# A change to a kernel

A Trainium2 kernel in raw Bass. Each change is traced through the code before it is run; then its result is given, and at the end why.

## The inputs

From the reference program:

~~~python
D_MODEL = 1024
BATCH = 1
SEQ = 256
DEPTH = 2
HEAD_DIM = 64
ROT_DIM = HEAD_DIM // 4
ROPE_THETA = 500000.0
NORM_EPS = 1e-6
MIX_WIDTH = D_MODEL
S5_WIDTH = MIX_WIDTH // 2
S5_GROUP = 16
S5_GROUPS = S5_WIDTH // S5_GROUP
S5_STATE = 64
MOBA_WIDTH = MIX_WIDTH - S5_WIDTH
MOBA_HEADS = MOBA_WIDTH // HEAD_DIM
MOBA_BLOCK = 256
MOBA_TOPK = 3
MOBA_QCHUNK = 32
EVEN_SPLITS = (S5_WIDTH, MOBA_WIDTH, MOBA_WIDTH, MOBA_WIDTH)
EVEN_PROJ = sum(EVEN_SPLITS)
RWKV_WIDTH = MIX_WIDTH // 2
RWKV_HEADS = RWKV_WIDTH // HEAD_DIM
RWKV_W_LORA = 64
RWKV_A_LORA = 64
RWKV_G_LORA = 128
RWKV_GN_EPS = 64e-5
RWKV_SPLITS = (RWKV_WIDTH, RWKV_WIDTH, RWKV_WIDTH, RWKV_W_LORA, RWKV_A_LORA, RWKV_G_LORA)
RWKV_PROJ = sum(RWKV_SPLITS)
DSA_WIDTH = MIX_WIDTH - RWKV_WIDTH
DSA_HEADS = DSA_WIDTH // HEAD_DIM
DSA_IDX_HEADS = 4
DSA_IDX_DIM = HEAD_DIM
DSA_TOPK = 256
DSA_QBLOCK = 128
DSA_SPLITS = (DSA_WIDTH, HEAD_DIM, HEAD_DIM, DSA_IDX_HEADS * DSA_IDX_DIM, DSA_IDX_DIM, DSA_IDX_HEADS)
~~~

The reference program's inputs, by name, type and shape:

~~~text
x: float32 [1, 256, 1024]
e_norm_mix: float32 [1, 1024]
e_w_in: float32 [1, 1024, 2048]
s5_a_re: float32 [1, 32, 64]
s5_a_im: float32 [1, 32, 64]
s5_log_dt: float32 [1, 32]
s5_b_re: float32 [1, 32, 64, 16]
s5_b_im: float32 [1, 32, 64, 16]
s5_c_re: float32 [1, 32, 16, 64]
s5_c_im: float32 [1, 32, 16, 64]
s5_d: float32 [1, 512]
s5_glu_w: float32 [1, 512, 512]
s5_glu_b: float32 [1, 512]
e_w_out: float32 [1, 1024, 1024]
e_norm_ffn: float32 [1, 1024]
ffn_w_gate: float32 [1, 1024, 2816]
ffn_w_up: float32 [1, 1024, 2816]
ffn_w_down: float32 [1, 2816, 1024]
o_norm_mix: float32 [1, 1024]
o_w_in: float32 [1, 1024, 2756]
rwkv_mu: float32 [1, 1792]
rwkv_w0: float32 [1, 512]
rwkv_w_up: float32 [1, 64, 512]
rwkv_a0: float32 [1, 512]
rwkv_a_up: float32 [1, 64, 512]
rwkv_g_up: float32 [1, 128, 512]
rwkv_k_k: float32 [1, 512]
rwkv_k_a: float32 [1, 512]
rwkv_r_k: float32 [1, 8, 64]
rwkv_ln_w: float32 [1, 512]
rwkv_ln_b: float32 [1, 512]
o_w_out: float32 [1, 1024, 1024]
o_norm_ffn: float32 [1, 1024]
moe_router: float32 [1, 1024, 8]
moe_w_gate: float32 [1, 8, 1024, 3584]
moe_w_up: float32 [1, 8, 1024, 3584]
moe_w_down: float32 [1, 8, 3584, 1024]
final_norm: float32 [1024]
~~~

## The kernel

This version passes the check below. Parts that the changes do not touch are left out, as marked.

~~~python
import math
from contextlib import ExitStack
import numpy as np
import concourse.bass as bass
from concourse import mybir
D, T, P = 1024, 256, 128
KD, NT = D // P, T // P
HD, HEADS = 64, 8
MW = HEADS * HD
KM = MW // P
G5, C5, N5 = 32, 16, 64
R5, LC = G5 // 2, 4
N4 = T // LC
FFN, FFE, NE = 2816, 3584, 8
FB = 512
# ... lines 16 to 19 left out
CAP = 96
# ... lines 21 to 26 left out
PAIR_SLOTS = 3
# ... lines 28 to 41 left out
def constants():
# ... lines 43 to 47 left out
    out["ones"] = np.ones((P, P), f)
# ... lines 49 to 52 left out
    out["time"] = np.broadcast_to(np.arange(T, dtype=f), (P, T)).copy()
# ... lines 54 to 71 left out
    out["earlier"] = (r < c).astype(f)
# ... lines 73 to 75 left out
    cos, sin = np.ones((P, T), f), np.zeros((P, T), f)
# ... lines 77 to 116 left out
def trunk(nc, a, consts_dram, out):
    f32, i32 = mybir.dt.float32, mybir.dt.int32
    ALU, ACT, AX = mybir.AluOpType, mybir.ActivationFunctionType, mybir.AxisListType.X
    ADD, SUB, MUL = ALU.add, ALU.subtract, ALU.mult
    v, act_, pe_ = nc.vector, nc.scalar, nc.tensor
# ... lines 122 to 125 left out
    def sem(name):
        if name not in sems:
            sems[name] = ctx.enter_context(nc.semaphore(name))
        return sems[name]
    STEPS = {"s5_prep": ["s5_raw", "pcol_first", "s5_angle", "s5p_ready", "s5_turns", "s5_powers", "s5_b", "u_scaled", "s5_gt",
                         "frac_ready", "h_ready", "s5_states", "out_hi0", "out_hi1", "glu_raw"],
             "s5_turned": ["s5_raw_T", "c_T", "K_done"],
             "s5_pool": ["s5_zero"],
# ... lines 134 to 140 stand in the diff
        return sem(of), STEPS[of].index(name) + 1
    f32r = mybir.dt.float32r
    spans = [("ring", PAIR_SLOTS * KD * FB), ("ring2", (SLOTS - PAIR_SLOTS) * KD * FB), ("arena", ARENA), ("yT", KD * T)]
    with ExitStack() as views:
        ring_r, ring2_r, arena_r, yT_r = (views.enter_context(nc.sbuf_tensor(n + "_r", [P, w], f32r)) for n, w in spans)
    ring, ring2, arena, yT_flat = (sb(n, w) for n, w in spans)
    coff, ncon = const_layout()
    NHEAD, NFIRST = coff["time"][0], coff["perm"][0]
    con = sb("con", ncon)
    hT = sb("hT", KD * T)[:, :].rearrange("p (k t) -> p k t", k=KD)
    xnT = sb("xnT", KD * T)[:, :].rearrange("p (k t) -> p k t", k=KD)
    yT = yT_flat[:, :].rearrange("p (k t) -> p k t", k=KD)
    pcol = sb("pcol", NVEC)
    bank = [ctx.enter_context(nc.psum_tensor(f"bank{i}", [P, 512], f32)) for i in range(8)]
    def C(name):
        o, n = coff[name]
        return con[:, o:o + n]
# ... lines 158 to 168 left out
    L0, end = carve(arena, 0, [("uT", KM * T), ("qT", KM * T), ("kT", KM * T), ("V", NT * MW),
                               ("um", 4 * T), ("pT", 512), ("Hre", R5 * 5 * C5), ("Him", R5 * 5 * C5), ("G", R5 * P),
                               ("X", R5 * N4), ("w2", R5 * N4), ("pow", 2 * R5 * 5), ("prm", 8 * R5)])
    assert end <= ARENA, end
    free_slots = (5 - PAIR_SLOTS) * KD * FB
    pre, end = carve(ring2, free_slots, [("xtok", NT * D), ("small", 16 * P), ("vecs", P), ("tl", P), ("B", 512),
                                        ("Cn", 512), ("Bz", 2 * R5 * 32), ("GT", R5 * N4)])
    assert end <= (SLOTS - PAIR_SLOTS) * KD * FB
# ... lines 177 to 265 left out
    def flat(ap):
        return ap.rearrange("p a b -> p (a b)")
# ... lines 268 to 272 left out
    L1, end = carve(arena, 0, L1_LAYOUT)
# ... lines 274 to 276 left out
    sc, end = carve(ring, 0, [("lw", KM * T), ("L", KM * T), ("Em", KM * T), ("KK", KM * T), ("A", KM * T),
# ... lines 278 to 280 left out
    sc6, end = carve(ring2, (6 - PAIR_SLOTS) * KD * FB, [("Z", MW), ("U", MW), ("S", MW // 2), ("Slam", MW // 2), ("ya", MW),
# ... lines 282 to 306 left out
    MOE_LAYOUT = [("xtok", NT * D), ("htok", NT * D), ("xhi", NT * D), ("ht", 2 * FM), ("onehot", 2 * NT * CAP),
# ... lines 308 to 313 left out
    MO, end = carve(arena, 0, MOE_LAYOUT)
# ... lines 315 to 321 left out
    hsq = MO["xhi"].rearrange("p (k t) -> p k t", k=KD)
# ... lines 323 to 325 left out
    mtok = MO["xtok"].rearrange("p (t d) -> p t d", t=NT)
    htok = MO["htok"].rearrange("p (t d) -> p t d", t=NT)
    onehot = MO["onehot"][:, 0:NT * CAP].rearrange("p (t s) -> p t s", t=NT)
# ... lines 329 to 345 left out
    router = MO["router"].rearrange("p (k e) -> p k e", k=KD)
    lg, e1, e2, t16, sel, gate, rank = (MO[n].rearrange("p (t e) -> p t e", t=NT) for n in (
# ... lines 348 to 381 left out
    def _(sp):
# ... lines 383 to 452 left out
        sp.wait_ge(*step("work_ready"))
# ... lines 454 to 462 left out
    def _(pool):
        pl = nc.gpsimd
        chain = [0]
        def link(ins):
            chain[0] += 1
            ins.then_inc(sem("pool_chain"), 1)
            pool.wait_ge(sem("pool_chain"), chain[0])
# ... lines 470 to 473 left out
        for t in range(NT):
            for dst, src in ((Kh, shf[:, 4:8, :]), (Bh, Ag)):
                for ci in range(2):
                    c = 2 * t + ci
                    cs_ = slice(CHUNK * c, CHUNK * c + CHUNK)
                    pl.tensor_tensor(dst[:, :, cs_], src[:, :, cs_],
                                     lam[:, :, c:c + 1].to_broadcast([P, KM, CHUNK]), MUL).then_inc(
# ... lines 481 to 484 left out
            pl.tensor_tensor(mk, mk, pair_mask[:, None, :].to_broadcast([P, HEADS, P]), MUL).then_inc(
# ... lines 486 to 514 left out
    def _(act):
# ... lines 516 to 525 left out
        def link(ins):
            chain[0] += 1
            ins.then_inc(sem("act_chain"), 1)
            act.wait_ge(sem("act_chain"), chain[0])
        def norm(n, h_ready):
            for i in range(4):
                h_ready(i)
                act_.activation(flat(xnT[:, 2 * i:2 * i + 2, :]), flat(hT[:, 2 * i:2 * i + 2, :]),
                                ACT.Square).then_inc(sem("sq_done"), 1)
            act.wait_ge(sem("ss_done"), n + 1)
            act_.activation(rstd[:, :], ss_bank(n), ACT.Sqrt, scale=1.0 / D, bias=C("eps")).then_inc(
                sem("rms_done"), 1)
        act.wait_ge(*step("pcol_first"))
        for h in range(2):
            for i in (2 * h, 2 * h + 1):
                act.wait_ge(sem("x_T"), i + 1)
                act_.activation(flat(hT[:, 2 * i:2 * i + 2, :]), bank[1 + i][:, :], ACT.Copy).then_inc(sem("x_copied"), 1)
# ... lines 543 to 550 left out
        act_.activation(s5t["half"], prm[:, 5, :], ACT.Sin, scale=TWO_PI / 2).then_inc(step("s5_sin")[0], 1)
        for i in range(4):
            act_.activation(flat(xnT[:, 2 * i:2 * i + 2, :]), flat(hT[:, 2 * i:2 * i + 2, :]), ACT.Square).then_inc(
                sem("sq_done"), 1)
        act.wait_ge(sem("ss_done"), 1)
        act_.activation(rstd[:, :], ss_bank(0), ACT.Sqrt, scale=1.0 / D, bias=C("eps")).then_inc(sem("rms_done"), 1)
        act.wait_ge(sem("vecs_T"), 2)
        act_.activation(pcol[:, VECS[0][1]:NVEC], bank[6][:, VECS[0][1]:NVEC], ACT.Copy).then_inc(step("pcol_ready")[0], 1)
# ... lines 559 to 561 left out
        def decays():
# ... lines 563 to 565 left out
            act_.activation(d0[:, :, :, 1:N4], prm[:, 7, :].rearrange("p (a b) -> p b a", b=2)[:, :, :, None].to_broadcast(
                [P, 2, R5 // 2, N4 - 1]), ACT.Copy).then_inc(
# ... lines 568 to 576 left out
        def tables():
# ... lines 578 to 581 left out
            act_.activation(s5w["ct"], frac, ACT.Sin, scale=-TWO_PI, bias=C("half_pi")).then_inc(
                step("table_ready")[0], 1)
        def attention(u, base, p, pT, o_dst):
            if u >= 2:
                act.wait_ge(sem("pv_done"), base + u - 1)
                act_.activation(o_dst(u - 2), bank[7][:, 0:P], ACT.Copy).then_inc(sem("o_copied"), 1)
# ... lines 588 to 595 left out
            if 1 <= u <= UNITS:
                act.wait_ge(sem("pt_done"), base + u)
                n = 2 * P * (unit(u - 1, base)[1] + 1)
                act_.activation(pT[:, 0:n], bank[7][:, 0:n], ACT.Copy).then_inc(sem("pt_copied"), 1)
        p0 = att["p"].rearrange("p (b j n) -> p b j n", b=2, j=2)
        p_even = att0["p"].rearrange("p (b j n) -> p b j n", b=2, j=2)
        for what, i in plan:
            if what == "C":
                act.wait_ge(*step("c_T"))
                act_.activation(HP[0][:, :, 0:C5], bank[2][:, 0:T].rearrange("p (r c) -> p r c", c=C5), ACT.Copy)
                act_.activation(HP[1][:, :, 0:C5], bank[2][:, T:2 * T].rearrange("p (r c) -> p r c", c=C5), ACT.Copy,
                                scale=-1.0).then_inc(step("c_copied")[0], 1)
                decays()
                spread_b()
            elif what == "X":
                for h in range(2):
                    act.wait_ge(sem("X_done"), h + 1)
                    act_.activation(L0["X"][:, 512 * h:512 * h + 512], bank[3 + h][:, :], ACT.Copy).then_inc(
                        sem("X_copied"), 1)
            elif what == "G":
                for h in range(4):
                    act.wait_ge(sem("G_done"), h + 1)
                    act_.activation(L0["G"][:, 512 * h:512 * h + 512], bank[h % 2][:, :], ACT.Copy).then_inc(
                        sem("G_copied"), 1)
                tables()
            elif what == "K":
                act.wait_ge(*step("K_done"))
                for g in range(P // C5):
                    last = act_.activation(KB[:, :, :, g, :].rearrange("p k j c -> p (k j) c"),
                                           bank[4][:, 0:T].rearrange("p (x c) -> p x c", c=C5), ACT.Copy,
                                           scale=C("group")[:, g:g + 1])
                last.then_inc(step("kernel_ready")[0], 1)
            elif what == "y":
# ... lines 629 to 631 left out
                act_.activation(Y5[:, 8 * i:8 * i + 8, 1:N4], bank[3 * i][:, :].rearrange(
                    "p (r n) -> p r n", r=8)[:, :, 1:N4], ACT.Copy).then_inc(sem("Y5_copied"), 1)
            elif what == "v" and i == 1:
                act.wait_ge(sem("proj_done"), 6)
                act_.activation(V0[:, 1, :], bank[PROJ_BANK[5]][:, :], ACT.Copy).then_inc(sem("proj_copied"), 1)
            elif what == "proj":
# ... lines 638 to 640 left out
                act_.activation(dst, bank[PROJ_BANK[i]][:, :], ACT.Copy).then_inc(sem("proj_copied"), 1)
# ... lines 642 to 653 left out
        def split_hi(n, x):
# ... lines 655 to 659 left out
            act_.activation(pair(h, src.shape[1])[0], src, ACT.Copy).then_inc(sem("hi_done"), 1)
# ... lines 661 to 665 left out
        def raw_norm(m, gname, behind_two=None, behind_squares=None):
            for i in range(2):
                scaled_hi(m, gname, i)
            for i in range(4):
# ... lines 670 to 673 left out
                act_.activation(flat(xnT[:, 2 * i:2 * i + 2, :]), flat(hT[:, 2 * i:2 * i + 2, :]),
                                ACT.Square).then_inc(sem("sq_done"), 1)
# ... lines 676 to 678 left out
            act_.activation(rstd[:, :], ss_bank(m), ACT.Sqrt, scale=1.0 / D, bias=C("eps")).then_inc(
                sem("rms_done"), 1)
        def split_xn(m, i):
            act.wait_ge(sem("xn_done"), 2 * m + i + 1)
            act.wait_ge(sem("pair_used"), FIRST_HALF[m] + i + 1)
            act_.activation(flat(XHI[m][:, 4 * i:4 * i + 4, :]), flat(xnT[:, 4 * i:4 * i + 4, :]), ACT.Copy).then_inc(
# ... lines 685 to 688 left out
        act_.activation(ghi, L0["um"], ACT.Copy).then_inc(step("glu_hi")[0], 1)
# ... lines 690 to 695 left out
        for h in range(3, 2 * len(ffn_steps) + 3):
# ... lines 697 to 709 left out
            if kind == "up":
# ... lines 711 to 714 left out
                act_.activation(flat(hhi[:, (c + 1) % 2, 0:w]), hprod[:, 0:w * T], ACT.Copy).then_inc(sem("hhi_done"), 1)
# ... lines 716 to 725 left out
        def odd_copy(p):
# ... lines 727 to 731 left out
            act_.activation(raw[:, n % 2, :, 1:T + 1], b[:, :].rearrange("p (k t) -> p k t", k=2), ACT.Copy).then_inc(
# ... lines 733 to 750 left out
        for t in range(NT):
            act_.activation(Vd[:, t, :], bank[2][:, T * t + HD:T * t + 2 * HD], ACT.Copy)
            act_.activation(wi[:, t, :], bank[2][:, T * t + P + HD:T * t + P + HD + 4], ACT.Copy,
                            scale=4 ** -0.5 * HD ** -0.5).then_inc(sem("kv_copied"), 1)
# ... lines 755 to 762 left out
        for dst, name in ((L1["lnw"], "rwkv_ln_w"), (L1["lnb"], "rwkv_ln_b")):
            act.dma_start(dst, a[name][0:1, :].to_broadcast([P, MW])).then_inc(sem("lora_loaded"), 16)
# ... lines 765 to 774 left out
        act_.activation(flat(Em), flat(Lc), ACT.Exp, scale=-DECAY)
        act_.activation(flat(Lc), flat(Lc), ACT.Exp, scale=DECAY)
        act_.activation(flat(lw), flat(lw), ACT.Exp, scale=DECAY).then_inc(step("exps_done")[0], 1)
# ... lines 778 to 780 left out
        def kk_wide():
            act.wait_ge(*step("kk_inv"))
            act_.activation(sc["tmp"].rearrange("p (i d) -> p i d", d=HD),
                            L1["st8"][:, 0:16][:, :, None].to_broadcast([P, 16, HD]), ACT.Copy).then_inc(
                step("kk_wide")[0], 1)
        def sparse_copy():
            act.wait_ge(*step("sparse0_done"))
            act.wait_ge(sem("shifted"), 7)
            for b in range(2):
                last = act_.activation(sparse_out[:, 512 * b:512 * b + 512], bank[b][:, :], ACT.Copy)
# ... lines 791 to 797 left out
        def yc_copy(t):
            act.wait_ge(sem("yc_T"), t + 1)
            act_.activation(yT[:, 0:KM, t * P:t * P + P], bank[6][:, :].rearrange("p (k n) -> p k n", k=KM),
                            ACT.Copy).then_inc(sem("yc_copied"), 1)
        for t in range(NT):
            act.wait_ge(sem("A_done"), 3 * t + 3)
            for j in range(2):
                last = act_.activation(MK[:, :, j, :, :], bank[4 + j][:, :].rearrange("p (f m n) -> p f m n", f=KM, m=2),
                                       ACT.Copy)
# ... lines 807 to 809 left out
            for i, n in enumerate(("Vt", "Kt", "Bt", "At")):
                act.wait_ge(sem("tok_T"), 4 * t + i + 1)
                act_.activation(sc[n], bank[6 + i % 2][:, :], ACT.Copy).then_inc(sem("tok_copied"), 1)
# ... lines 813 to 815 left out
            act_.activation(sc["GV"], bank[0][:, :], ACT.Copy).then_inc(sem("GV_copied"), 1)
            act.wait_ge(sem("WT_done"), t + 1)
            act_.activation(WT[:, 1], bank[7][:, 0:T].rearrange("p (f n) -> p f n", f=KM), ACT.Copy).then_inc(
                sem("WT_copied"), 1)
            act.wait_ge(sem("gate_done"), t + 1)
            act_.activation(sc["gs"], bank[3][:, :], ACT.Copy)
            act_.activation(L1["bon"], bank[7][:, T:T + HEADS], ACT.Copy).then_inc(sem("gate_copied"), 1)
            for ci in range(2):
                c, R = 2 * t + ci, slice(CHUNK * ci, CHUNK * ci + CHUNK)
                act.wait_ge(*((sem("U_done"), c) if c else (sem("U0_done"), 1)))
                act_.activation(sc["U"][R, 0:T], Ubank[0][R, :], ACT.Copy).then_inc(sem("U_copied"), 1)
            act.wait_ge(sem("ya_done"), t + 1)
            act_.activation(sc["yb"], sc["ya"], ACT.Square).then_inc(sem("ya_squared"), 1)
            act.wait_ge(sem("gn_var"), t + 1)
            act_.activation(st8[:, 2, :], st8[:, 1, :], ACT.Sqrt, scale=1.0 / HD, bias=C("gn_eps")).then_inc(
                sem("gn_std"), 1)
        yc_copy(NT - 1)
        act.dma_start(router, a["moe_router"][0].rearrange("(k p) e -> p k e", p=P)).then_inc(
# ... lines 834 to 853 stand in the diff
                act_.activation(htok[:, t, 512 * i:512 * i + 512], bank[4 + 2 * t + i][:, :], ACT.Copy).then_inc(
                    sem("htok_copied"), 1)
        def gather_copy():
            for i, b in enumerate(GATHER_BANKS):
                last = act_.activation(xg[:, 2 * i:2 * i + 2, :],
                                       bank[b][:, 0:2 * CAP].rearrange("p (k s) -> p k s", k=2), ACT.Copy)
            last.then_inc(sem("xg_copied"), 1)
        def y_store(n):
            act.wait_ge(sem("Y_copied"), 2 * n + 1)
            act.wait_ge(sem("Y_side"), n)
            act.dma_start(rows_dram[(n - 1) * CAP:n * CAP, :], MO["Y"][0:CAP, :]).then_inc(sem("x_in_Y_out"), 16)
        def y_main(n):
            if not isinstance(n, int):
                act.wait_ge(sem("x_in_Y_out"), 16 * NE)
            elif n > 1:
                act.wait_ge(sem("x_in_Y_out"), 16 * n)
            else:
                act.wait_ge(sem("x_stored"), 32)
            act.wait_ge(sem("block_used"), NEB * n)
            act_.activation(*y_sides(2), ACT.Copy)
# ... lines 874 to 883 stand in the diff
        def run_item(it, peeled=False):
            if not peeled:
                y_main(it)
                if isinstance(it, int):
                    y_store(it)
            for j, (kind, c, x) in enumerate(expert_blocks):
                if kind == "gate" and x == halves(c) - 1:
# ... lines 891 to 900 left out
        act.wait_ge(*step("work_ready"))
# ... lines 902 to 906 left out
        act_.activation(MO["m12"][:, 14:15], C("eps"), ACT.Sqrt)
        for t in range(NT):
            act.wait_ge(sem("acc_final"), t + 1)
            link(act_.activation(MO["xtok"][:, t * D:t * D + D], htok[:, t, :], ACT.Square,
                                 accum_out=MO["m12"][:, 8 + t:9 + t]))
            act_.activation(MO["m12"][:, 10 + t:11 + t], MO["m12"][:, 8 + t:9 + t], ACT.Sqrt, scale=1.0 / D,
                            bias=C("eps")).then_inc(sem("final_rms"), 1)
    @block.vector
    def _(dve):
        chain = [0]
        def link(ins):
            chain[0] += 1
            ins.then_inc(sem("dve_chain"), 1)
            dve.wait_ge(sem("dve_chain"), chain[0])
        ar, ai, dts = small[0], small[1], small[2]
        dve.wait_ge(sem("s5_a_loaded"), 16 * 4)
        v.tensor_copy(small[3].rearrange("r (s p) -> r s p", s=2), dts[:, 0:2][:, :, None].to_broadcast([R5, 2, N5])).then_inc(
# ... lines 924 to 933 left out
        def scale_xn(gname):
            for k in range(KD):
                last = v.scalar_tensor_tensor(xnT[:, k, :], hT[:, k, :], col(gname, k), rstd[:, :], MUL, MUL)
                if k % 4 == 3:
                    last.then_inc(sem("xn_done"), 1)
# ... lines 939 to 1006 left out
        for i in range(4):
            last = v.tensor_tensor(xnT[:, 2 * i:2 * i + 2, :], yT[:, 2 * i:2 * i + 2, :],
                                   rstd[:, None, :].to_broadcast([P, 2, T]), MUL)
            if i % 2:
                last.then_inc(sem("xn_done"), 1)
# ... lines 1012 to 1048 left out
        link(v.tensor_tensor(cols(frac), C("time")[:, None, None, 0:N4].to_broadcast(shc),
                             prm[:, 6, :].rearrange("p (a b) -> p b a", b=2)[:, :, :, None].to_broadcast(shc), MUL))
# ... lines 1051 to 1117 left out
        for what, i in plan:
# ... lines 1119 to 1242 left out
        def odd_copy(p):
            dve.wait_ge(*odd_ready(p))
            b, i = bank[ODD_BANKS[p]], ODD_PAIRS[p]
            if i < 7:
                ins = by_rstd(raw[:, shift_place(i) % 2, :, 1:T + 1], b)
            elif i < 10:
                ins = by_rstd(draw[:, 2 * i - 14:2 * i - 12, :], b)
            else:
                v.tensor_tensor(draw[:, 6, :], b[:, 0:T], rstd[:, :], MUL)
                ins = v.tensor_tensor(draw[0:HD + 4, 7, :], b[0:HD + 4, T:2 * T], rstd[0:HD + 4, :], MUL)
            ins.then_inc(sem("odd_copied"), 1)
# ... lines 1254 to 1275 left out
        def index_scores(t):
# ... lines 1277 to 1281 left out
            for h in range(1, 4):
                ins = v.scalar_tensor_tensor(acc, relu[:, h, 0:nk], wi[:, t, h:h + 1], acc, MUL, ADD)
                if h < 3:
                    link(ins)
                else:
                    ins.then_inc(sem("acc_done"), 1)
# ... lines 1288 to 1395 left out
        for t in range(NT):
            for hh in range(2):
                fs = slice(2 * hh, 2 * hh + 2)
                dve.wait_ge(sem("A_done"), 3 * t + hh + 1)
                for j in range(2):
                    v.tensor_tensor(MB4[:, fs, j, :], bank[2 * hh + j][:, 0:T].rearrange("p (f x) -> p f x", f=2),
                                    pair_mask[:, None, :].to_broadcast([P, 2, P]), MUL)
                    v.tensor_tensor(T4[:, fs, j, :], bank[2 * hh + j][:, T:T + P].rearrange("p (f n) -> p f n", f=2),
                                    C("level1")[:, None, :].to_broadcast([P, 2, CHUNK]), MUL)
                    last = v.tensor_tensor(TT5[:, fs, j, :],
                                           bank[2 * hh + j][:, T + P:2 * T].rearrange("p (f n) -> p f n", f=2),
                                           C("level1T")[:, None, :].to_broadcast([P, 2, CHUNK]), MUL)
                last.then_inc(sem("A_copied"), 1)
                dve.wait_ge(sem("A_copied"), 2 * t + hh + 1)
                hs_ = slice(4 * hh, 4 * hh + 4)
                eye = C("eye")[:, None, :].to_broadcast([P, 4, CHUNK])
                v.tensor_tensor(TT[:, hs_, :], TT[:, hs_, :], eye, ADD)
                v.tensor_tensor(Tm[:, hs_, :], Tm[:, hs_, :], eye, ADD).then_inc(sem("T_ready"), 1)
            for n, m in enumerate(LEVELS[1:]):
                for hh in range(2):
                    q = (t * 5 + n) * 2 + hh
                    dve.wait_ge(sem("Z_done"), q + 1)
                    v.tensor_tensor(Zm[:, 4 * hh:4 * hh + 4, :], bank[3 * hh][:, 0:T].rearrange("p (h n) -> p h n", h=4),
                                    C(f"level{m}")[:, None, :].to_broadcast([P, 4, CHUNK]), MUL).then_inc(
# ... lines 1420 to 1430 left out
            if t == 0:
                dve.wait_ge(*step("sparse0_copied"))
                link(v.tensor_tensor(hT[:, :, 0:P], hT[:, :, 0:P], sparse_out.rearrange("p (k n) -> p k n", k=KD), ADD))
            dve.wait_ge(sem("lora_loaded"), 16 * 5)
            for ci in range(2):
                c, R = 2 * t + ci, slice(CHUNK * ci, CHUNK * ci + CHUNK)
# ... lines 1437 to 1441 left out
                if c < NCH - 1:
# ... lines 1443 to 1449 left out
                    link(v.tensor_tensor(Slam, Sc, lam[:, :, c + 1:c + 2].to_broadcast([P, KM, HD]), MUL))
# ... lines 1451 to 1458 left out
            for j in range(2):
                last = v.tensor_tensor(ya4[:, :, j, :], yp[j], st_j[:, 0, j, :][:, :, None].to_broadcast([P, KM, HD]), ADD)
# ... lines 1461 to 1463 left out
                dve.wait_ge(sem("yc_T"), t)
            v.tensor_tensor(sc["yq"], sc["ya"], P1, MUL)
            dve.wait_ge(sem("ya_squared"), t + 1)
            v.tensor_reduce(st8[:, 1, :], sc["yb"].rearrange("p (h n) -> p h n", h=HEADS), AX, ADD).then_inc(
                sem("gn_var"), 1)
            dve.wait_ge(sem("gn_std"), t + 1)
            link(v.reciprocal(st8[:, 3, :], st8[:, 2, :]))
# ... lines 1471 to 1482 stand in the diff
        dve.wait_ge(sem("logits_done"), 1)
        cp(m12[:, 8:10], bank[7][:, NT * NE:NT * NE + NT]).then_inc(sem("ss_done"), 1)
        link(cp(flat(lg), bank[7][:, 0:NT * NE]))
        def first_max(e_out, x, m):
            link(v.tensor_reduce(m, x, AX, ALU.max))
            link(v.tensor_tensor(e_out, x, m[:, :, None].to_broadcast([P, NT, NE]), ALU.is_equal))
            link(v.tensor_tensor_scan(flat(t16), C("restart8"), flat(e_out), 0.0, MUL, ADD))
            link(v.scalar_tensor_tensor(flat(e_out), flat(t16), 1.0, flat(e_out), ALU.is_le, MUL))
        first_max(e1, lg, m12[:, 0:2])
        link(v.scalar_tensor_tensor(flat(lg), flat(e1), -3.0e38, flat(lg), MUL, ADD))
        first_max(e2, lg, m12[:, 2:4])
        v.tensor_tensor(flat(sel), flat(e1), flat(e2), ADD).then_inc(step("sel_ready")[0], 1)
        dve.wait_ge(sem("rms_done"), 4)
        link(v.reciprocal(m12[:, 12:14], m12[:, 10:12]))
        link(v.tensor_tensor(m12[:, 2:4], m12[:, 2:4], m12[:, 0:2], SUB))
        v.tensor_tensor(m12[:, 2:4], m12[:, 2:4], m12[:, 12:14], MUL).then_inc(step("m12_done")[0], 1)
        link(v.tensor_scalar(flat(t16), flat(sel), -1.0, 4096.0, ADD, MUL))
# ... lines 1500 to 1509 stand in the diff
        link(v.tensor_tensor(m12[:, 4:6], m12[:, 4:6], m12[:, 6:8], MUL))
        link(v.tensor_tensor(gate, e1, m12[:, 6:8][:, :, None].to_broadcast([P, NT, NE]), MUL))
        link(v.tensor_tensor(e2, e2, m12[:, 4:6][:, :, None].to_broadcast([P, NT, NE]), MUL))
        link(v.tensor_tensor(flat(gate), flat(gate), flat(e2), ADD))
        link(v.tensor_scalar(cnt[:, 1, :], cnt[:, 0, :], CAP + 0.5, None, ALU.is_gt))
        for n in range(2, -(-T // CAP)):
            link(v.scalar_tensor_tensor(cnt[:, 1, :], cnt[:, 0, :], n * CAP + 0.5, cnt[:, 1, :], ALU.is_gt, ADD))
        link(v.tensor_tensor_scan(cnt[:, 2, :], C("ones")[:, 0:NE], cnt[:, 1, :], float(NE), MUL, ADD))
        link(v.tensor_tensor(cnt[:, 3, :], cnt[:, 2, :], cnt[:, 1, :], SUB))
# ... lines 1519 to 1522 left out
        link(v.tensor_tensor(oh, item, cnt[:, 3, :][:, None, :].to_broadcast(sh3), ALU.is_ge))
        link(v.tensor_tensor(ohx, item, cnt[:, 2, :][:, None, :].to_broadcast(sh3), ALU.is_lt))
        link(v.tensor_tensor(oh, oh, ohx, MUL))
        off = MO["off"].rearrange("p (i e) -> p i e", e=NE)
        link(v.tensor_tensor(off, item, cnt[:, 3, :][:, None, :].to_broadcast(sh3), SUB))
        link(v.tensor_scalar(off, off, 1.0, float(CAP), ADD, MUL))
        link(v.tensor_tensor(off, off, oh, MUL))
        link(v.tensor_tensor(oh, oh, first, ADD))
        link(v.tensor_tensor(ohx, oh, C("expert")[:, None, :].to_broadcast(sh3), MUL))
        link(v.tensor_reduce(MO["ef"][:, 0:ITEMS], ohx, AX, ADD))
        link(cp(MO["ef"][:, ITEMS:ITEMS + 1], cnt[:, 2, NE - 1:NE]))
        v.tensor_copy(work_list[:, :], MO["ef"]).then_inc(step("work_ready")[0], 1)
        link(v.tensor_reduce(MO["offi"], MO["off"].rearrange("p (i e) -> p i e", e=NE), AX, ADD))
        for t in range(NT):
            link(v.tensor_tensor(ohx, oh, rank[:, t, :][:, None, :].to_broadcast(sh3), MUL))
            link(v.tensor_reduce(slotp[:, t, 0:ITEMS], ohx, AX, ADD))
            link(v.tensor_tensor(slotp[:, t, 0:ITEMS], slotp[:, t, 0:ITEMS], MO["offi"], SUB))
            link(v.tensor_tensor(ohx, oh, gate[:, t, :][:, None, :].to_broadcast(sh3), MUL))
# ... lines 1541 to 1552 left out
        link(v.tensor_scalar(time0, C("time")[0:CAP, :], float(-T), None, ADD))
        def y_side(n):
# ... lines 1555 to 1565 left out
            for i in range(2):
                y, hi, lo = (x[0:CAP, FB * i:FB * i + FB] for x in (MO["Y"], Yhi, Ylo))
# ... lines 1568 to 1571 left out
        def find_tokens(it):
            n = bass.ds(it + 1, 1)
            for t in range(NT):
                last = v.tensor_scalar(mine[:, t, :], C("time")[:, 0:CAP], slotp[:, t, n], None, ALU.is_equal)
            last.then_inc(sem("find"), 1)
            dve.wait_ge(sem("find"), FIND * it + 1)
            for a in range(4):
                for b in range(CAP // 32):
# ... lines 1580 to 1583 left out
            v.tensor_tensor(picked, mineT0[0:CAP, :], time0, MUL).then_inc(sem("find"), 1)
            dve.wait_ge(sem("find"), FIND * it + 3)
            at = MO["m12"][0:CAP, 0:1]
# ... lines 1587 to 1590 left out
            v.tensor_copy(token_of[0:CAP, :], at).then_inc(sem("find"), 1)
# ... lines 1592 to 1639 left out
        def run_item(it, peeled=False):
# ... lines 1641 to 1646 left out
            for j, (kind, c, x) in enumerate(expert_blocks):
# ... lines 1648 to 1655 left out
                if kind == "up" and c == 1 and x:
                    if scattered_by_products(it):
# ... lines 1658 to 1660 left out
                        v.tensor_scalar(mineT[0:CAP, :], mineT0[0:CAP, :], 1.0, None, MUL).then_inc(
# ... lines 1662 to 1693 left out
    def _(pe):
# ... lines 1695 to 1697 left out
        ident = C("ident")
# ... lines 1699 to 1705 left out
        def turn_vecs(b, n):
            pe_.transpose(b[:, 0:n], pre["vecs"][0:n, :], ident[0:n, 0:n]).then_inc(sem("vecs_T"), 1)
# ... lines 1708 to 1716 left out
        def keep_warm(b, n):
            for _ in range(n):
                pe_.matmul(b[:, 0:2 * P], ident, con[:, 0:2 * P], start=True, stop=True)
        def norm(n):
            spare = bank[0 if n else 6]
            keep_warm(spare, WARM["norm_in"][n])
            for k in range(KD):
                if k % 2 == 0:
                    pe.wait_ge(sem("sq_done"), 4 * n + k // 2 + 1)
# ... lines 1726 to 1728 left out
        def square_sums(n, i):
            pe.wait_ge(sem("sq_done"), 4 * n + i + 1)
            for k in (2 * i, 2 * i + 1):
                last = pe_.matmul(ss_bank(n), C("ones"), xnT[:, k, :], start=(k == 0), stop=(k == KD - 1),
                                  skip_group_check=True)
# ... lines 1734 to 1914 left out
        for what, i in plan:
            if what in S5_STEPS and what != "out":
                S5_STEPS[what]()
            elif what == "proj":
                if i == 0:
                    pe.wait_ge(sem("vecs_loaded"), 16 * (len(VECS) - 1))
                    turn_vecs(bank[6], NVEC)
                    pe.wait_ge(sem("xn_done"), 2)
# ... lines 1923 to 2081 left out
        def whole_half(n, x, b, first_bank_done):
            loaded(n)
            pe.wait_ge(sem("xn_done"), 6)
# ... lines 2085 to 2113 left out
        for t in range(NT):
            pe_.transpose(bank[2][:, T * t:T * t + P], draw[:, 4, t * P:t * P + P], ident)
            pe_.transpose(bank[2][:, T * t + P:T * t + P + HD + 4], draw[0:HD + 4, 7, t * P:t * P + P],
                          ident[0:HD + 4, 0:HD + 4]).then_inc(sem("kv_T"), 1)
# ... lines 2118 to 2142 left out
        def project_sparse(w):
# ... lines 2144 to 2150 left out
            for i in range(KD):
                last = pe_.matmul(bank[i // 4][:, (i % 4) * P:(i % 4) * P + P],
                                  view(NOUT + i // 4)[:, KM + w, (i % 4) * P:(i % 4) * P + P],
                                  yT[:, KM + w, 0:P], start=(w == 0 and i % 4 == 0), stop=(w == KM - 1),
                                  skip_group_check=True)
# ... lines 2156 to 2242 left out
        for t in range(NT):
# ... lines 2244 to 2294 left out
            def hcol(f, j):
                return slice((2 * f + j) * HD, (2 * f + j) * HD + HD)
            def jcol(f, j):
                return slice(T * j + f * HD, T * j + f * HD + HD)
# ... lines 2299 to 2321 left out
            for j in range(2):
                for f in range(KM):
                    for R, A in zip(ROWS, ACROSS):
                        last = pe_.matmul(Ubank[j][R, HD * f:HD * f + HD], TT[A, 2 * f + j, :], sc["GV"][A, jcol(f, j)],
                                          start=(f == 0), stop=False, skip_group_check=True)
            last.then_inc(sem("U0_done"), 1)
            for f in range(KM):
                for j in range(2):
                    for R in ROWS:
                        last = pe_.matmul(Ybank[j][R, HD * f:HD * f + HD], MK[R, f, j, 1, :], sc["Vt"][R, hcol(f, j)],
                                          start=(f == 0), stop=False, skip_group_check=True)
            last.then_inc(sem("y0_done"), 1)
            for ci in range(2):
                c = 2 * t + ci
                R = ROWS[ci]
                tR = slice(CHUNK * c, CHUNK * c + CHUNK)
                if c:
# ... lines 2339 to 2342 left out
                    for f in range(KM):
                        for j, rows in enumerate(ROWS):
                            last = pe_.matmul(Ubank[j][R, HD * f:HD * f + HD], WT[rows, ci, f, :], Sc[rows, f, :],
                                              start=False, stop=(f == KM - 1), skip_group_check=True)
                    last.then_inc(sem("U_done"), 1)
                if c < NCH - 1:
                    for f in range(KM):
                        for j, rows in enumerate(ROWS):
                            pe_.matmul(bank[0][rows, HD * f:HD * f + HD], sc["Kt"][R, hcol(f, j)],
                                       sc["Vt"][R, hcol(f, j)], start=(f == 0), stop=False, skip_group_check=True)
                if c:
                    for f in range(KM):
                        for j, rows in enumerate(ROWS):
                            last = pe_.matmul(Ybank[j][R, HD * f:HD * f + HD], AR[rows, f, 1, tR], Sc[rows, f, :],
                                              start=False, stop=False, skip_group_check=True)
# ... lines 2358 to 2360 left out
                if c < NCH - 1:
                    for f in range(KM):
                        for j, rows in enumerate(ROWS):
                            last = pe_.matmul(bank[0][rows, HD * f:HD * f + HD], sc["Bt"][R, hcol(f, j)],
                                              sc["U"][R, jcol(f, j)], start=False, stop=(f == KM - 1),
                                              skip_group_check=True)
# ... lines 2367 to 2369 left out
                for f in range(KM):
                    for j in range(2):
                        last = pe_.matmul(Ybank[j][R, HD * f:HD * f + HD], MB[R, f, j, 1, :], sc["U"][R, jcol(f, j)],
                                          start=False, stop=(f == KM - 1), skip_group_check=True)
            last.then_inc(sem("y_done"), 1)
        EARLY = 5
        pe.wait_ge(sem("gate_copied"), NT)
        project_sparse_late(range(EARLY))
        yc_transpose(NT - 1)
        pe.wait_ge(sem("ya_done"), NT)
# ... lines 2380 to 2401 stand in the diff
            for k in range(KD):
                last = pe_.transpose(bank[b0 + k // 4][:, (k % 4) * P:(k % 4) * P + P], src[:, k, t * P:t * P + P], ident)
# ... lines 2404 to 2419 stand in the diff
                    last = pe_.matmul(bank[GATHER_BANKS[k // 2]][:, (k % 2) * CAP:(k % 2) * CAP + CAP],
                                      mtok[:, t, k * P:k * P + P], onehot[:, t, :], start=(t == 0),
                                      stop=(t == 1))
            last.then_inc(sem("gather_done"), 1)
        def scatter(t, b=6):
            for i in range(2):
                cols = slice(FB * i, FB * i + FB)
                pe_.matmul(bank[b + i][:, :], mineT[0:CAP, t * P:t * P + P], Yhi[0:CAP, cols], start=True, stop=False)
                last = pe_.matmul(bank[b + i][:, :], mineT[0:CAP, t * P:t * P + P], Ylo[0:CAP, cols], start=False,
                                  stop=True)
            last.then_inc(sem("scatter_done"), 1)
# ... lines 2431 to 2436 stand in the diff
            for i in range(n):
                for m in range(3):
                    pe_.matmul(bank[b + i][QUAD[m], 0:FM], x(m), w[:, FB * i:FB * i + FM], start=start, stop=stop,
                               skip_group_check=True)
            side = w.rearrange("p (i n) -> p i n", i=n)[:, :, FM:FB]
            for m in range(3):
                i, o = side_place(m) if n == 2 else (0, P * m)
                last = pe_.matmul(bank[b + i][QUAD[3], o:o + n * P].rearrange("p (i n) -> p i n", i=n), x(m), side,
                                  start=start and o == 0, stop=stop, skip_group_check=True)
# ... lines 2446 to 2493 left out
        pe.wait_ge(*step("work_ready"))
# ... lines 2495 to 2522 left out
~~~

## The check

Each version is built for the chip and then run in the instruction-level simulator with its race detector on. The run must end, and the outputs must be finite and agree with the reference within bounds. A version can fail by a data race, a semaphore race, a deadlock, NaN or inf, wrong values, a read of memory that it has not written, or a refusal by the build. The simulator fills memory that was never written with NaN and refuses most reads of bytes that still belong to an earlier tile.

## Change 1, to the kernel above

~~~diff
--- before.py
+++ after.py
@@ -134,7 +134,7 @@
              "s5_act": ["xw_first", "xw_all", "s5_sin", "pcol_ready", "c_copied", "d0_ready", "b_spread", "table_ready", "kernel_ready", "glu_hi"],
              "rwkv_prep": ["first_lo", "kk_raw", "L_done", "kk_inv", "rk_done", "tilde_half", "tilde_done"],
              "rwkv_act": ["kk_sq", "kk_norm", "exps_done", "kk_wide", "sparse0_copied"],
-             "routing": ["sel_ready", "m12_done", "work_ready"],
+             "routing": ["hsq_summed", "sel_ready", "m12_done", "count_read", "work_ready"],
              "rwkv_turned": ["kk_ss", "kk_back", "sparse0_done"]}
     def step(name):
         of = [k for k in STEPS if name in STEPS[k]][0]
@@ -834,20 +834,21 @@
             sem("router_loaded"), 16)
         act.dma_start(MO["gfin"], a["final_norm"].rearrange("(o d) -> o d", o=1).to_broadcast([P, D])).then_inc(
             sem("gfin_loaded"), 16)
+        def xtok_copy(i):
+            for t in range(NT):
+                act.wait_ge(sem("xtok_T"), 2 * i + t + 1)
+                act_.activation(mtok[:, t, 512 * i:512 * i + 512], bank[2 * t + i][:, :], ACT.Copy).then_inc(
+                    sem("xtok_copied"), 1)
         for i in range(4):
             act.wait_ge(sem("h_added"), 9 + i)
             act_.activation(flat(hsq[:, 2 * i:2 * i + 2, :]), flat(hT[:, 2 * i:2 * i + 2, :]), ACT.Square).then_inc(
                 sem("sq_done"), 1)
+            if i == 2:
+                xtok_copy(0)
         act.wait_ge(sem("ss_done"), 4)
         act_.activation(MO["m12"][:, 10:12], MO["m12"][:, 8:10], ACT.Sqrt, scale=1.0 / D, bias=C("eps")).then_inc(
             sem("rms_done"), 1)
-        act.wait_ge(*step("m12_done"))
-        act_.activation(MO["m12"][:, 4:6], MO["m12"][:, 2:4], ACT.Exp).then_inc(sem("m12_exp"), 1)
-        for t in range(NT):
-            for i in range(2):
-                act.wait_ge(sem("xtok_T"), 2 * t + i + 1)
-                act_.activation(mtok[:, t, 512 * i:512 * i + 512], bank[2 * t + i][:, :], ACT.Copy,
-                                scale=MO["m12"][:, 12 + t:13 + t]).then_inc(sem("xtok_copied"), 1)
+        xtok_copy(1)
         def htok_copy(t):
             for i in range(2):
                 act.wait_ge(sem("htok_T"), 2 * t + i + 1)
@@ -874,10 +875,15 @@
             act_.activation(MO["Y"][0:CAP, 0:FM], bank[4][0:CAP, 0:FM], ACT.Copy).then_inc(sem("Y_copied"), 1)
             act_.activation(MO["Y"][0:CAP, FB:FB + FM], bank[5][0:CAP, 0:FM], ACT.Copy).then_inc(sem("Y_copied"), 1)
         htok_copy(0)
+        act.wait_ge(*step("m12_done"))
+        act_.activation(MO["m12"][:, 4:6], MO["m12"][:, 2:4], ACT.Exp).then_inc(sem("m12_exp"), 1)
         act.wait_ge(sem("gather_done"), 1)
         gather_copy()
         htok_copy(1)
-        act.wait_ge(sem("xtok_copied"), 4)
+        for t in range(NT):
+            act_.activation(mtok[:, t, :], mtok[:, t, :], ACT.Copy, scale=MO["m12"][:, 12 + t:13 + t]).then_inc(
+                sem("xtok_copied"), 1)
+        act.wait_ge(sem("xtok_copied"), 6)
         act.dma_start(x_dram[0:T, :].rearrange("(t p) d -> p t d", p=P), mtok).then_inc(sem("x_stored"), 16)
         act.wait_ge(sem("zero_row"), 1)
         act.dma_start(x_dram[T:T + 1, :], MO["Y"][0:1, :]).then_inc(sem("x_stored"), 16)
@@ -1471,12 +1477,22 @@
             link(v.tensor_tensor(yq3, yq3, st8[:, 3, :][:, :, None].to_broadcast([P, HEADS, HD]), MUL))
             dve.wait_ge(sem("p2_ready"), t + 1)
             v.tensor_tensor(sc["yq"], sc["yq"], sc["P2"], ADD).then_inc(sem("bonus_used"), 1)
+        def add_hsq(i):
+            dve.wait_ge(sem("sq_done"), 12 + i + 1)
+            ins = v.tensor_tensor(flat(hsq[:, 0:2, :]), flat(hsq[:, 0:2, :]), flat(hsq[:, 2 * i:2 * i + 2, :]), ADD)
+            if i == 3:
+                ins.then_inc(step("hsq_summed")[0], 1)
+            else:
+                link(ins)
         for i in range(4):
             add_h(i, bank[2 + i], 9 + i)
             dve.wait_ge(sem("h_added"), 9 + i)
             for k in (2 * i, 2 * i + 1):
                 last = v.tensor_scalar(xnT[:, k, :], hT[:, k, :], col("o_norm_ffn", k), None, MUL)
             last.then_inc(sem("xn_done"), 1)
+            if i > 1:
+                add_hsq(i - 1)
+        add_hsq(3)
         def cp(dst, src):
             return v.tensor_copy(dst, src)
         m12 = MO["m12"]
@@ -1500,10 +1516,13 @@
         dve.wait_ge(sem("rank_done"), 1)
         link(v.tensor_tensor(flat(rank), bank[6][:, 0:NT * NE], flat(t16), ADD))
         for t in range(NT):
-            last = v.tensor_scalar(onehot[:, t, :], C("time")[:, 0:CAP], rank[:, t, 0:1], None, ALU.is_equal)
+            last = v.tensor_scalar(onehot[:, t, :], C("time")[:, 0:CAP], rank[:, t, 0:1], m12[:, 12 + t:13 + t],
+                                   ALU.is_equal, MUL)
+        last.then_inc(sem("onehot_ready"), 1)
         cnt = MO["cnt"].rearrange("p (a e) -> p a e", a=4)
-        cp(cnt[:, 0, :], bank[6][:, NT * NE:NT * NE + NE]).then_inc(sem("onehot_ready"), 1)
-        dve.wait_ge(sem("onehot_ready"), 1)
+        dve.wait_ge(sem("rank_done"), 2)
+        cp(cnt[:, 0, :], bank[6][:, NT * NE:NT * NE + NE]).then_inc(step("count_read")[0], 1)
+        dve.wait_ge(*step("count_read"))
         dve.wait_ge(sem("m12_exp"), 1)
         link(v.tensor_scalar(m12[:, 6:8], m12[:, 4:6], 1.0, None, ADD))
         link(v.reciprocal(m12[:, 6:8], m12[:, 6:8]))
@@ -2380,22 +2399,28 @@
         project_sparse_late(range(EARLY, KD))
         pe.wait_ge(sem("yc_copied"), NT)
         pe.wait_ge(sem("o_copied"), 2 * UNITS)
+        def turn_scaled(k):
+            for t in range(NT):
+                last = pe_.transpose(bank[2 * t + k // 4][:, (k % 4) * P:(k % 4) * P + P], xnT[:, k, t * P:t * P + P], ident)
+                if k % 4 == 3:
+                    last.then_inc(sem("xtok_T"), 1)
         def route_part(i):
             if not i:
                 pe.wait_ge(sem("router_loaded"), 16)
-            for what, ready, n in (("logits", "xn_done", 6), ("squares", "sq_done", 12)):
-                pe.wait_ge(sem(ready), n + i + 1)
+            pe.wait_ge(sem("xn_done"), 6 + i + 1)
+            for t in range(NT):
+                for k in (2 * i, 2 * i + 1):
+                    pe_.matmul(bank[7][:, t * NE:t * NE + NE], xnT[:, k, t * P:t * P + P], router[:, k, :],
+                               start=(k == 0 and t == 0), stop=(k == KD - 1), skip_group_check=True)
+            if i == 3:
+                pe.wait_ge(*step("hsq_summed"))
                 for t in range(NT):
-                    for k in (2 * i, 2 * i + 1):
-                        tc, end = slice(t * P, t * P + P), (k == KD - 1)
-                        if what == "logits":
-                            last = pe_.matmul(bank[7][:, t * NE:t * NE + NE], xnT[:, k, tc], router[:, k, :],
-                                              start=(k == 0 and t == 0), stop=end, skip_group_check=True)
-                        else:
-                            last = pe_.matmul(bank[7][:, NT * NE + t:NT * NE + t + 1], hsq[:, k, tc], C("ones")[:, 0:1],
-                                              start=False, stop=end, skip_group_check=True)
-            if i == 3:
+                    for k in range(2):
+                        last = pe_.matmul(bank[7][:, NT * NE + t:NT * NE + t + 1], hsq[:, k, t * P:t * P + P],
+                                          C("ones")[:, 0:1], start=False, stop=(k == 1), skip_group_check=True)
                 last.then_inc(sem("logits_done"), 1)
+            for k in (2 * i, 2 * i + 1):
+                turn_scaled(k)
         out_projection(NOUT, route_part)
         route_part(3)
         def to_tokens(src, t, b0, done):
@@ -2404,16 +2429,17 @@
                 if k % 4 == 3:
                     last.then_inc(sem(done), 1)
         pe.wait_ge(sem("h_added"), 12)
-        for t in range(NT):
-            to_tokens(xnT, t, 2 * t, "xtok_T")
+        to_tokens(hT, 0, 4, "htok_T")
+        keep_warm(bank[6], 3)
         pe.wait_ge(*step("sel_ready"))
-        pe_.matmul(bank[6][:, 0:NE], C("earlier"), sel[:, 0, :], start=True, stop=True)
-        pe_.matmul(bank[6][:, NE:2 * NE], C("ones"), sel[:, 0, :], start=True, stop=False)
-        pe_.matmul(bank[6][:, NE:2 * NE], C("earlier"), sel[:, 1, :], start=False, stop=True)
-        pe_.matmul(bank[6][:, 2 * NE:3 * NE], C("ones"), sel[:, 0, :], start=True, stop=False)
-        pe_.matmul(bank[6][:, 2 * NE:3 * NE], C("ones"), sel[:, 1, :], start=False, stop=True).then_inc(
+        sel0 = sel[:, 0:1, :].to_broadcast([P, 2, NE])
+        pe_.matmul(bank[6][:, NE:3 * NE].rearrange("p (t e) -> p t e", t=2), C("ones"), sel0, start=True, stop=False,
+                   skip_group_check=True)
+        pe_.matmul(bank[6][:, 0:2 * NE], C("earlier"), flat(sel), start=False, stop=True, skip_group_check=True).then_inc(
             sem("rank_done"), 1)
-        to_tokens(hT, 0, 4, "htok_T")
+        pe_.matmul(bank[6][:, 2 * NE:3 * NE], C("ones"), sel[:, 1, :], start=False, stop=True,
+                   skip_group_check=True).then_inc(sem("rank_done"), 1)
+        keep_warm(bank[7], 2)
         def gather_first():
             for k in range(KD):
                 for t in range(NT):
@@ -2431,6 +2457,7 @@
         pe.wait_ge(sem("xtok_copied"), 2 * NT)
         pe.wait_ge(sem("onehot_ready"), 1)
         gather_first()
+        pe.wait_ge(*step("count_read"))
         to_tokens(hT, 1, 6, "htok_T")
         def by_tokens(b, x, w, start, stop):
             n = w.shape[1] // FB
~~~

### Trace

1. Hunks in order.
   - STEPS "routing" becomes hsq_summed 1, sel_ready 2, m12_done 3, count_read 4, work_ready 5.
   - ACT: `xtok_copy(i)` reads banks 0..3 into `mtok`, unscaled. `xtok_copy(0)` follows square 2, and `xtok_copy(1)` follows the Sqrt.
   - ACT: Exp moves behind `htok_copy(0)`. `mtok` is scaled in place after the gather, and the wait becomes `xtok_copied` 6.
   - DVE: `add_hsq` folds `hsq` into its first two k blocks.
   - DVE: `onehot` carries the factor `m12[:, 12+t]`. `onehot_ready` moves to it. The count read waits for `rank_done` 2 and posts count_read.
   - PE: `turn_scaled` writes banks 0..3 inside `route_part`; the squares take two products per t.
   - PE: `to_tokens(hT, 0, 4)` moves ahead of the rank products. There are three rank products in bank 6, two `rank_done` increments, and `keep_warm` on banks 6 and 7.
   - PE: a count_read wait stands before `to_tokens(hT, 1, 6)`.

2. Routing counts. DVE posts hsq_summed (1), sel_ready (2), m12_done (3), count_read (4) and work_ready (5) in that order. `step` computes each threshold by index, so the printed waiters move with the list. Closed.

3. Does `turn_scaled` overwrite projection results? The DVE reads `bank[2 + i]` in `add_h`. Part 0 (k=0,1) writes banks 0 and 2 after `xn_done` 7, which follows `h_added` 9, so bank 2 has been read. Part 1 writes the same two banks. Part 2 (k=4,5) writes banks 1 and 3 after `xn_done` 9, behind the read of bank 3. The last part does the same behind 10. Banks 4 and 5 are not touched here. For banks 0 and 1, the ACT reads of the RWKV part precede `yc_copy(NT - 1)`, and PE waited for `yc_copied` NT. Closed.

4. `xtok_T` order. k=3 gives t=0 (1, bank 0) and t=1 (2, bank 2); k=7 gives 3 (bank 1) and 4 (bank 3). `xtok_copy(0)` waits 1 and 2 and reads banks 0 and 2. `xtok_copy(1)` waits 3 and 4 and reads `bank[2*t+1]`, that is 1 and 3. While ACT reads 0 and 2, PE writes 1 and 3. Columns `512*i` match k//4. Closed.

5. Is there a cycle? ACT stops after square 2 until `xtok_T` 2, which needs `xn_done` 8. DVE posts that before any `add_hsq`. `add_hsq(1)` and `(2)` need `sq_done` 14 and 15, both posted before ACT stops. `add_hsq(3)` needs 16, after `xtok_copy(0)`. PE needs hsq_summed only in part 3. `logits_done` comes before the last transposes, so `ss_done` 4 and then `xtok_copy(1)` follow. When `out_projection` calls its hook is left out, but part 1 depends on nothing later. No cycle appears.

6. Squares. `add_hsq(1)` waits 14, so blocks 0 and 1 are both written. The link orders each in-place add before the next. Four groups fold into two k blocks, and PE sums k=0,1 with `stop=(k == 1)`. The logits' start at k=0, t=0 cleared bank 7's bits, so columns 16 and 17 are overwritten on first write and then accumulated. Sums are right.

7. Scaled one-hot. The two scalars are [P,1] fp32 SBUF operands, which is legal. `m12[:, 12:14]` was written by a linked reciprocal. The gather gives x·rstd as before. Could `onehot` serve item 0's scatter as well? Lines of the expert work are left out, so this stays open and carries little weight.

8. In-place scaling of `mtok`. ACT waits for `gather_done` 1, and PE had waited for `xtok_copied` 2*NT = 4 before gathering, so the ACT copies have landed and PE's reads are over. The m12_done wait covers the factors. Counts 5 and 6 follow, and the DMA waits 6. Closed.

9. `mtok` is written earlier, at arena offset 0. By `xtok_T` 2 the PE is past its sparse and RWKV products, and DVE past its RWKV steps. No printed access of the old data remains.

10. Rank values. Product 1 (`start=True`) writes ones·sel0 to columns 8:16 and 16:24, and clears the bits of the bank. Product 2 covers 0:16: columns 0:8 have clear bits and are overwritten with earlier·sel0; 8:16 accumulates earlier·sel1. Product 3 adds ones·sel1 to 16:24. This equals the old three groups. `keep_warm(bank[6], 3)` ran first; its bits are cleared by product 1. `keep_warm(bank[7], 2)` follows sel_ready, after the linked logits reads. Values close.

11. Who orders the accesses to bank 6? Product 2 carries `rank_done` 1. Product 3, `pe_.matmul(bank[6][:, 2 * NE:3 * NE], ... sel[:, 1, :] ...)`, follows with no wait and posts `rank_done` 2. DVE has
   `dve.wait_ge(sem("rank_done"), 1)` and then `link(v.tensor_tensor(flat(rank), bank[6][:, 0:NT * NE], flat(t16), ADD))`.
   DVE reads columns 0:16 of bank 6 on 128 partitions. PE may be writing columns 16:24 of the same bank on the same quadrants. The `rank_done` 2 wait comes only before the count copy. Neither PE nor DVE has a wait that orders product 3 with the rank read. Before the change `rank_done` sat on the last product, and this pair was ordered.

12. Do disjoint columns excuse it? The Trainium skill, on PSUM, says a TensorE write and a VectorE read in one bank and quadrant collide at disjoint columns too, and that PSUM must be guarded by bank and quadrant. The quadrants are all shared here. Product 3 is short (N=8) and issues right behind product 2, so a purely timed test could find it finished before DVE starts; that makes the overlap possible on the clock, while the missing order holds on every schedule.

13. Remaining places. `gather_first` waits for `xtok_copied` 4 and `onehot_ready` 1. `GATHER_BANKS` is left out; the old code wrote banks 6 and 7 right after the gather with no printed wait, which points to banks 0..3. `to_tokens(hT, 1, 6)` waits for count_read, behind both bank 6 reads. `to_tokens(hT, 0, 4)` uses banks 4 and 5 after `h_added` 12. ACT's Exp needs m12_done, and DVE waits for `m12_exp` after count_read. All close.

14. Weighing. The one printed fault is the rank read of bank 6 after `rank_done` 1 with product 3 unordered. It is a PSUM bank conflict and comes before the expert work. A check that looks only at overlapping bytes or at short timing could let it through. Whether `onehot` serves as item 0's scatter matrix is a lesser open point. The forecast is a report of an unordered bank access, with real doubt.

Verdict before the run: it fails with a data race (chance of passing: 46 in 100).

### Result

The version failed with a data race.

~~~text
PsumBankConflict: PSUM bank conflict (core 0): DVE READ(bank6) and the earlier PE WRITE(bank6) both use PSUM bank 6, partitions 0-31, and nothing orders them: the earlier instruction is PE instruction #3832 and engine DVE is only synchronized with PE instructions through #3831.
Prior Instruction I-8064 :  PE Matmult out=[dt.float32@bank6_set+16:[[512, 128], [1, 8]]] in=[dt.float32@arena_set+13002:[[14120, 128], [1, 8]], dt.float32@con_set+128:[[3718, 128], [1, 128]]] start_tensor_calc=False stop_tensor_calc=True tile_size=(128, 128) tile_position=(0, 0)  update:S[rank_done]++1
Current Instruction I-2561 : DVE TensorTensor wait:S[rank_done]>=1 out=[dt.float32@arena_set+13026:[[14120, 128], [1, 16]]] in=[dt.float32@bank6_set:[[512, 128], [1, 16]], dt.float32@arena_set+12978:[[14120, 128], [1, 16]]] op=AluOpType.add  update:S[dve_chain]++1
~~~

## Trying a fix

Step 11 found this. PE #3832, writing `bank6_set+16`, is product 3, whose own increment is `rank_done` 2; the DVE rank read waits only for 1, which covers PE through #3831. A repair must put product 3 before that read, since both products share one bank.

~~~diff
--- before.py
+++ after.py
@@ -1514,5 +1514,5 @@
         v.tensor_tensor(m12[:, 2:4], m12[:, 2:4], m12[:, 12:14], MUL).then_inc(step("m12_done")[0], 1)
         link(v.tensor_scalar(flat(t16), flat(sel), -1.0, 4096.0, ADD, MUL))
-        dve.wait_ge(sem("rank_done"), 1)
+        dve.wait_ge(sem("rank_done"), 2)
         link(v.tensor_tensor(flat(rank), bank[6][:, 0:NT * NE], flat(t16), ADD))
         for t in range(NT):
~~~

Count 2 is posted by product 3 itself, so both bank 6 reads follow all three products. PE needs nothing from the DVE between products 2 and 3, so no cycle arises, and the later wait for 2 is merely already met. The remaining risk lies behind the message: left-out lines may build item 0's scatter matrix from the now scaled `onehot`, which would give wrong values. That keeps real doubt in a patch that is otherwise secure. Chance of passing: 77 in 100.

The patched version passed the check.

The pass confirms that `rank_done` 2 orders product 3 before the rank read, and that no wrong value was hidden behind the message; the patched version was not run on a chip. The patch cures the fault. It gives up the rank read going ahead of product 3 and leaves the later wait for 2 redundant. The sentence before the run that a repair must put product 3 before the rank read was too strict: a PE wait for the rank read ahead of product 3, or another bank for product 3, would also answer the report. The forecast's worry over item 0's scatter was a guess at left-out lines. No other printed place needs mending.

## Why change 1 failed

The rule is on the Trainium skill's PSUM page: guard PSUM by bank and quadrant, not by address. A wait for the write to the columns that a reader uses is therefore not enough.

Before the change the only `rank_done` stood on the last of the bank 6 products, which ordered all of them.

On a chip an overlap in time would be a real collision: the skill measured the error at disjoint columns too, and wrong data in colliding reads. Whether these short accesses overlap is not run.

The trace in hindsight. The forecast before the first run was right. Step 11 decided it, and step 12 supplied the bank and quadrant rule. The result settles the doubt of step 14, whether a check that looks only at overlapping bytes would let the pair through: disjoint columns of one bank are reported. Step 7 (item 0's scatter) rested on left-out lines, as did step 13's inference that `GATHER_BANKS` are banks 0..3 and part of step 9. The patched version touches none of these, and it passed.

To carry over. When a group of matmuls into one PSUM bank is reordered or its semaphore split, check that each access by another engine to that bank and quadrant is ordered, before or after, against every matmul of the group, and not just against the write to the columns it uses.
